# A change to a kernel

A Trainium2 kernel in raw Bass. Each change is traced through the code before it is run; then its result is given, and at the end why.

## The inputs

From the reference program:

~~~python
D_MODEL = 1024
BATCH = 1
SEQ = 512
DEPTH = 2
N_MIXERS = 2
N_A = (DEPTH + 1) // 2
N_B = DEPTH // 2
HG_EXPAND = 128
HG_HEADS = D_MODEL // 128
HG_FDIM = HG_HEADS * HG_EXPAND
HG_VDIM = D_MODEL // HG_HEADS
HG_CHUNK = 64
FOX_HEAD_DIM = 64
FOX_HEADS = D_MODEL // FOX_HEAD_DIM
FOX_BLOCK = 128
D_FF = 4 * D_MODEL
N_MOD = 6
EPS = 1e-6
kernel_name = "hybrid_hgrn2_fox_adaln_block"
_drawn_inputs = setup_inputs
def setup_inputs(seed: int = 0) -> dict:
    key = jax.random.key(seed)
    ks = jax.random.split(key, 20)
    D, F = D_MODEL, HG_FDIM
    nrm = jax.random.normal
    return {
        "x": nrm(ks[0], (BATCH, SEQ, D), jnp.float32),
        "c": nrm(ks[1], (BATCH, D), jnp.float32),
        "w_mod": nrm(ks[2], (DEPTH, D, N_MOD * D), jnp.float32) * (0.5 * D ** -0.5),
        "b_mod": nrm(ks[3], (DEPTH, N_MOD * D), jnp.float32) * 0.02,
        "norm1_w": 1.0 + 0.05 * nrm(ks[4], (DEPTH, D), jnp.float32),
        "norm2_w": 1.0 + 0.05 * nrm(ks[5], (DEPTH, D), jnp.float32),
        "hg_w_in": nrm(ks[6], (N_A, D, 2 * F + 2 * D), jnp.float32) * D ** -0.5,
        "hg_w_out": nrm(ks[7], (N_A, D, D), jnp.float32) * D ** -0.5,
        "hg_lb": 0.5 * nrm(ks[8], (DEPTH + 1, F), jnp.float32),
        "hg_gn_w": 1.0 + 0.05 * nrm(ks[9], (N_A, HG_VDIM), jnp.float32),
        "fox_w_in": nrm(ks[10], (N_B, D, 4 * D + FOX_HEADS), jnp.float32) * D ** -0.5,
        "fox_b_f": jax.random.uniform(ks[11], (N_B, FOX_HEADS), jnp.float32, 1.0, 4.0),
        "fox_qn_w": 1.0 + 0.05 * nrm(ks[12], (N_B, FOX_HEAD_DIM), jnp.float32),
        "fox_kn_w": 1.0 + 0.05 * nrm(ks[13], (N_B, FOX_HEAD_DIM), jnp.float32),
        "fox_w_out": nrm(ks[14], (N_B, D, D), jnp.float32) * D ** -0.5,
        "mlp_w1": nrm(ks[15], (DEPTH, D, D_FF), jnp.float32) * D ** -0.5,
        "mlp_w2": nrm(ks[16], (DEPTH, D_FF, D), jnp.float32) * D_FF ** -0.5,
        "final_w": 1.0 + 0.05 * nrm(ks[17], (D,), jnp.float32),
    }
def setup_inputs(seed=0):
    import zlib
    import numpy as np
    out = dict(_drawn_inputs(seed))
    spreads = {}
    factors = {'norm1_w': 3.949,
     'hg_lb': 8.0,
     'hg_gn_w': 4.854,
     'fox_qn_w': 21.494,
     'fox_kn_w': 8.0,
     'norm2_w': 4.5}
    for name, (base, spread) in spreads.items():
        noise = np.random.default_rng([zlib.crc32(name.encode()), seed]).standard_normal(out[name].shape)
        drawn = base * np.exp(spread * noise) if base else spread * noise
        out[name] = __import__('jax').numpy.asarray(drawn.astype(out[name].dtype))
    for name, factor in factors.items():
        out[name] = (out[name] * factor).astype(out[name].dtype)
    return out
~~~

## The kernel

This version passes the check below. Parts that the changes do not touch are left out, as marked.

~~~python
import numpy as np
import concourse.bass as bass
import concourse.mybir as mybir
from concourse.alu_op_type import AluOpType as ALU
from contextlib import ExitStack
F32 = mybir.dt.float32
F32R = mybir.dt.float32r
BF16 = mybir.dt.bfloat16
U8 = mybir.dt.uint8
ACT = mybir.ActivationFunctionType
AX = mybir.AxisListType
P = 128
T = 512
TT = T // P
D = 1024
KT = D // P
# ... lines 17 to 22 left out
GW = D // GROUPS
# ... lines 24 to 28 left out
C_N1, C_N2, C_FIN, C_LB, C_GN, C_QN, C_KN, C_BF, C_BMOD = 0, 16, 32, 40, 64, 65, 66, 67, 68
C_C = C_BMOD + 96
C_ALL = C_C + 8
SH1, SC1, G1, SH2, SC2, G2 = (8 * i for i in range(6))
MASKED = 8
# ... lines 34 to 39 stand in the diff
    with keep:
        def sem(name):
            return keep.enter_context(nc.semaphore(name))
        def sb(name, shape, dt, ctx=keep):
            return ctx.enter_context(nc.sbuf_tensor(name, shape, dt))
# ... lines 45 to 48 left out
        par = sb("par", [P, C_ALL], F32)
# ... lines 50 to 55 left out
        ident = sb("ident", [P, P], F32)
# ... lines 57 to 60 left out
        rst = sb("rst", [P, 64], F32)
        den = sb("den", [P, 64], F32)
        meand = sb("meand", [P, 2], F32)
        scr = [sb(f"scr{i}", [P, T], F32) for i in range(2)]
# ... lines 65 to 115 left out
        banks = keep.enter_context(nc.psum_tensor("bank03", [P, 4 * T], F32))
        c_bank = banks[:, 0:2 * T]
        ps = [banks[:, T * i:T * i + T] for i in range(4)]
        ps += [keep.enter_context(nc.psum_tensor(f"bank{i}", [P, T], F32)) for i in range(4, 8)]
# ... lines 120 to 137 left out
        x_sq, x_upd = sem("x_sq"), sem("x_upd")
        x_acc = sem("x_acc")
        pe_half = sem("pe_half")
        n_sum, n_var, n_rst, n_bc = (sem(n) for n in ("n_sum", "n_var", "n_rst", "n_bc"))
# ... lines 142 to 155 left out
        fss = sem("fss")
        f_gate = sem("f_gate")
        f_var, f_rst, f_nrm, f_tr, f_te, f_lo = (
            sem(n) for n in ("f_var", "f_rst", "f_nrm", "f_tr", "f_te", "f_lo"))
        s_pe, s_ns, s_p, s_n, s_tr, s_pt, s_pv, s_o = (
# ... lines 161 to 166 stand in the diff
        UPD_AT = [0, 12, 20, 30, 42, 50]
        SQ_AT = {1: 0, 2: 12, 3: 22, 4: 34}
        ADD_AT = {1: 0, 2: 9, 3: 16, 4: 25}
        SUMS_BANK = {1: (0, 6), 2: (2, 3), 3: (0, 6), 4: (2, 3)}
        SPREAD_BANK = {1: (4, 5), 2: (2, 3), 3: (4, 5), 4: (2, 3)}
        def from_w_out(n):
            return n in (1, 3)
        def part(th):
            return slice(TH * th, TH * th + TH)
        def norm_at(n, th):
            return 2 * n + th
        def h_at(n, th, k):
            return KT + 2 * KT * (n - 1) + KT * th + k + 1
        def squares_at(n, th):
            return SQ_AT[n] + ((8, 12) if from_w_out(n) else (8, 10))[th]
        def adds_at(n, th):
            return ADD_AT[n] + ((6, 9) if from_w_out(n) else (6, 7))[th]
        def t_buf(th, k):
            i = (KT * th + k) % 4
            return scr[i // 2][:, part(i % 2)]
# ... lines 187 to 217 left out
        V, S, G, PE = nc.vector, nc.scalar, nc.gpsimd, nc.tensor
# ... lines 219 to 222 left out
        def cols(t, i):
            return t[:, P * i:P * (i + 1)]
# ... lines 225 to 238 left out
        def _(sp):
            sp.dma_start(par[:, :], params).then_inc(par_in, 16)
            for i in range(4):
                sp.dma_start(x[:, 2 * i:2 * i + 2, :], x_t[:, 2 * i:2 * i + 2, :]).then_inc(x_in[i], 16)
            def first_rows(m):
                sp.dma_start(modf[:, m, :], mod_rows[m]).then_inc(modf_in[m], 16)
            def weight(quad, j):
                sp.dma_start(raw[:, j, :], stream[bass.ds(quad * 4 + j, 1)].rearrange("b p n -> (b p) n")
                             ).then_inc(raw_in[j], 16)
            def modulation(m, s):
                sp.wait_ge(mod_used, m - 1)
                sp.dma_start(mring[:, s, :], mod_rows[bass.ds(m + 16, 1)].rearrange("b p n -> (b p) n")
# ... lines 251 to 258 left out
            for j in range(4):
                sp.wait_ge(w_lo, j + 1)
                weight(1, j)
                if j < 2:
                    sp.dma_start(mring[:, j, :], mod_rows[16 + j]).then_inc(mod_in[j], 16)
                else:
                    modulation(j, j % 2)
            def both(first, end, ahead):
                with sp.Fori(first, end) as q:
                    for j in range(4):
                        sp.wait_ge(w_lo, (q - 1) * 4 + j + 1)
                        weight(q, j)
                        modulation((q - ahead) * 4 + j, j % 2)
            def alone(first, end):
                with sp.Fori(first, end) as q:
                    for j in range(4):
                        sp.wait_ge(w_lo, (q - 1) * 4 + j + 1)
                        weight(q, j)
            both(2, 9, 1)
            alone(9, 11)
# ... lines 279 to 288 stand in the diff
            def hi_ahead(quad, j):
                act.wait_ge(pe_blk, quad * 4 + j + 1)
                act.wait_ge(raw_in[j], quad * 16 + 32)
                S.activation(whi[:, j, :], raw[:, j, :], ACT.Copy).then_inc(w_hi, 1)
            def upper(n, th, first, end, h, shift):
                for k in range(first, end):
                    act.wait_ge(h_t, h_at(n, th, k))
                    S.activation(h[0][:, k, part(th)], t_buf(th, k), ACT.Identity,
                                 bias=mod[:, shift + k:shift + k + 1]).then_inc(h_hi, 1)
            def upper_32(n, first, end, h, shift):
                for k in range(first, end):
                    at = KT + POOL_LOWS * (n // 2) + k + 1
                    act.wait_ge(h_t, h_at(n, 0, k))
                    S.activation(t_buf(0, k), t_buf(0, k), ACT.Identity,
                                 bias=mod[:, shift + k:shift + k + 1]).then_inc(h_32, 1)
                    act.wait_ge(h_32, at)
                    S.activation(h[0][:, k, part(0)], t_buf(0, k), ACT.Copy).then_inc(h_hi, 1)
            def square(n, upd, i, add, t, cols_, dst):
                act.wait_ge(x_upd, upd)
                act.wait_ge(x_acc, add)
                S.activation(dst[:, cols_], x[:, t, cols_], ACT.Square).then_inc(x_sq, 1)
            def square_half(n, th, t):
# ... lines 311 to 313 left out
                square(n, upd, 0, add, t, part(th), sqb)
            act.wait_ge(par_in, 16)
            S.activation(csil[:, :], par[:, C_C:C_C + KT], ACT.Silu).then_inc(cact, 1)
            act.wait_ge(lb_mx, 1)
            S.activation(lbc[:, 24:48], lbc[:, 0:24], ACT.Exp).then_inc(lb_ex, 1)
            for i in range(4):
# ... lines 320 to 322 left out
                S.activation(scr[i % 2][:, :], x[:, 2 * i, :], ACT.Square).then_inc(sq0, 1)
                if i in (1, 2):
                    act.wait_ge(c_bc, 1)
                    S.activation(cb[:, T * (i - 1):T * i], ps[i - 1][:, :], ACT.Copy).then_inc(cb_in, 1)
            def first_hi(j):
                act.wait_ge(raw_in[j], 16)
                S.activation(whi[:, j, :], raw[:, j, :], ACT.Copy).then_inc(w_hi, 1)
            def upper_0(k):
# ... lines 331 to 336 left out
                S.activation(scr[k % 2][:, :], xn[:, k, :], ACT.Identity, scale=gain[:, k:k + 1],
                             bias=mod[:, SH1 + k:SH1 + k + 1]).then_inc(h_32, 1)
                act.wait_ge(h_32, k + 1)
                S.activation(h0[0][:, k, :], scr[k % 2][:, :], ACT.Copy).then_inc(h_hi, 1)
# ... lines 341 to 345 left out
            for k in range(1, KT):
                if k >= SCALES:
                    m = KT + k
                    act.wait_ge(scale_mul, k - SCALES + 1)
                    S.activation(modf[:, m, :], modf[:, m, :], ACT.Copy,
                                 accum_out=mod[:, m:m + 1]).then_inc(scale_sum, 1)
                upper_0(k)
            def odd_columns(g, j):
                act.wait_ge(qup, 18 * g + j + 1)
                S.activation(qx[:, j, :, P:QX],
                             second_halves(hq[:, j, :], 1).rearrange("p (t b) o -> p t (b o)", t=TT), ACT.Copy
                             ).then_inc(q_odd, 1)
            def hg_dense(s, b):
# ... lines 359 to 366 left out
                if b < 2:
                    S.activation(hgate[:, j, :], ps[6 + j][:, :], ACT.Silu).then_inc(ev_g, 1)
                elif b < 4:
                    if g:
                        act.wait_ge(lvl, 18 * s + 2)
                    S.activation(qx[:, j, :, 0:P], ps[4 + j][:, :].rearrange("p (t q) -> p t q", q=P), ACT.Silu).then_inc(ev_q, 1)
                elif b < 6:
                    S.activation(hf[:, at, :], ps[6 + j][:, :], ACT.Sigmoid)
                    S.activation(hk[:, at, :], ps[6 + j][:, :], ACT.Sigmoid, scale=-1.0).then_inc(ev_f, 1)
                elif b == 7:
                    for i in range(2):
                        S.activation(hv[:, 2 * i:2 * i + 2, GW * (g % 2):GW * (g % 2) + GW],
                                     ps[(4 if g else 2) + i][:, :].rearrange("p (t v) -> p t v", v=GW), ACT.Copy).then_inc(ev_v, 1)
# ... lines 380 to 385 left out
            def hg_core(s, slot):
                p0 = 2 * (s % 2)
                if slot == SPLITS - 1:
                    for j in range(GH):
                        act.wait_ge(lvl, 18 * s + 16 + 2)
                        S.activation(hf[:, p0 + j, :], level_bank(j)[:, :], ACT.Copy)
                        S.activation(hk[:, p0 + j, 256:512], ps[1][:, 256 * j:256 * j + 256], ACT.Copy).then_inc(off, 1)
                elif slot == SPLITS:
                    for j in range(GH):
                        act.wait_ge(o_pe, 2 * s + j + 1)
                        S.activation(hk[:, p0 + j, :], ps[3 - j][:, :], ACT.Square)
                        S.activation(hq[:, j, :], ps[3 - j][:, :], ACT.Copy).then_inc(o_ev, 1)
                elif slot == SPLITS + 2:
                    for j in range(GH):
                        act.wait_ge(y_t, 2 * s + j + 1)
                        S.activation(y0[0][:, 2 * s + j, :], scr[j][:, :], ACT.Copy).then_inc(y_hi, 1)
# ... lines 402 to 408 left out
            def turnover(n, q0, h, shift):
# ... lines 410 to 424 left out
                if from_w_out(n):
# ... lines 426 to 433 left out
                    upper_32(n, 4, POOL_LOWS, h, shift)
                    square_half(n, 1, 7)
                    upper(n, 0, POOL_LOWS, KT, h, shift)
                    hi_ahead(q0, 3)
                    upper(n, 1, 0, KT, h, shift)
# ... lines 439 to 446 stand in the diff
                    hi_ahead(q0, 1)
                    upper(n, 0, 0, 3, h, shift)
                    hi_ahead(q0, 2)
                    upper(n, 0, 3, 6, h, shift)
                    square_half(n, 1, 7)
# ... lines 452 to 454 left out
            def mlp(layer, a, h, shift):
                base = layer * LAYER_QUADS + Q_MLP
                for half in range(2):
                    with act.Fori(0, 4) as q:
                        for j in range(4):
# ... lines 460 to 463 left out
                            S.activation(scr[j % 2][:, :], ps[j][:, :], ACT.Relu).then_inc(ff_r, 1)
                            hi_ahead(q + base + 8 * half, j)
                            act.wait_ge(ff_sq, ff_n + 1)
                            S.activation(tile(a[0], q * 4 + j), scr[j % 2][:, :], ACT.Copy).then_inc(ff_hi, 1)
                    if layer == 0 and half:
                        act.wait_ge(wf_in, 16)
                        S.activation(wfs[0][:, :], wf[:, :], ACT.Copy).then_inc(f_w, 1)
# ... lines 471 to 481 left out
            def fox_evict(s, b):
                n = 4 * L + 6 + 8 * s + b
                g = s + 1
                what, j, bank = dense_of(s, b)
                act.wait_ge(pe_blk, n + 1)
                if what == "g":
                    S.activation(gs[:, j, :], ps[bank + j][:, :], ACT.Copy).then_inc(fx_g, 1)
                elif what in "qk" and j:
                    w = "qk".index(what)
                    for i in range(2):
# ... lines 492 to 496 left out
                        S.activation((sqb, acc)[i][:, :], ps[bank + i][:, :], ACT.Square)
                        S.activation(qkt[w][:, 2 * i:2 * i + 2, :],
                                     ps[bank + i][:, :].rearrange("p (t v) -> p t v", v=GW),
                                     ACT.Copy).then_inc(fx_q, 1)
                elif what == "v" and j:
                    for i in range(2):
                        S.activation(vt[:, 2 * i:2 * i + 2, GW * (g % 2):GW * (g % 2) + GW],
                                     ps[bank + i][:, :].rearrange("p (t v) -> p t v", v=GW), ACT.Copy).then_inc(fx_v, 1)
# ... lines 505 to 507 left out
            def exponents(s, u):
# ... lines 509 to 512 left out
                S.activation(prob[:, u % 2, 0:n], scr[u % 2][:, 0:n], ACT.Exp, scale=-1.0,
                             bias=small[:, c:c + 1], accum_out=den[:, c:c + 1]).then_inc(s_p, 1)
            def gates(s):
                act.wait_ge(fx_g, 2 * s + 2)
                S.activation(gs[:, :, :], gs[:, :, :], ACT.Sigmoid).then_inc(f_gate, 1)
            def turned_out(s, f, w):
                act.wait_ge(f_tr, turns_done(s, f, w))
                S.activation(qk_hi[w][:, f, :], ps[turn_bank(s, f, w)][:, :], ACT.Copy,
                             scale=(qkw[:, 0:1], par[:, C_KN:C_KN + 1])[w]).then_inc(f_te, 1)
            def y_upper(s):
                for f in range(2):
                    act.wait_ge(fy_t, 2 * s + f + 1)
                    S.activation(y1[0][:, 2 * s + f, :], (acc, sqb)[f][:, :], ACT.Copy).then_inc(fy_hi, 1)
# ... lines 526 to 529 left out
            S.activation(gs[:, 0, :], ps[0][:, :], ACT.Abs, bias=par[:, C_BF:C_BF + 1]).then_inc(ac, 1)
            act.wait_ge(ac, 1)
            S.activation(gs[:, 0, :], gs[:, 0, :], ACT.Exp, scale=-1.0).then_inc(ac, 1)
            act.wait_ge(ac, 2)
            S.activation(gs[:, 0, :], gs[:, 0, :], ACT.Ln, bias=1.0).then_inc(f_ln, 1)
# ... lines 535 to 570 left out
        def _(pool):
            G.memset(ident[:, :], 0.0).then_inc(gp, 1)
            G.memset(mhalf[:, :], -0.5).then_inc(gp, 1)
# ... lines 574 to 579 left out
            G.tensor_copy(identb[:, :], ident[:, :]).then_inc(gp, 1)
            G.memset(causal[:, :], 0.0).then_inc(gp, 1)
# ... lines 582 to 585 left out
            G.memset(dots[:, 0:1], 0.0).then_inc(consts, 1)
            at_gp = [6]
            def mask(lv):
# ... lines 589 to 594 left out
                G.memset(v[:, :, 1, :], 1.0).then_inc(gp, 1)
# ... lines 596 to 599 left out
                G.affine_select(out=v[:, :, 1, :], in_=v[:, :, 1, :], compare_op=ALU.is_gt, fill=0.0,
                                base=m, pattern=[[2 * m, nb], [0, m]], channel_multiplier=-1).then_inc(gp, 1)
                pool.wait_ge(gp, n + 3)
                G.tensor_copy(masks[:, lv, :], mtmp[:, :]).then_inc(gp, 1)
# ... lines 604 to 606 left out
            def lo(quad_plus, j):
                pool.wait_ge(w_hi, quad_plus * 4 + j + 1)
                G.tensor_tensor(wlo[:, j, :], raw[:, j, :], whi[:, j, :].bitcast(F32), ALU.subtract).then_inc(w_lo, 1)
            def root(ready, ready_at, n, done, at=0):
                pool.wait_ge(ready, ready_at)
                G.tensor_tensor(rst[:, at:at + n], ssq[:, at:at + n], mhalf[:, 0:n], ALU.pow).then_inc(done, 1)
            pool.wait_ge(n_var, 1)
            for i in (0, 2):
                ins = G.tensor_tensor(rst[:, i:i + 2], ssq[:, i:i + 2], mhalf[:, 0:2], ALU.pow)
# ... lines 616 to 620 left out
            for k in range(SCALES, KT):
                pool.wait_ge(modf_in[KT + k], 16)
                G.tensor_tensor(modf[:, KT + k, :], modf[:, KT + k, :], cb[:, :], ALU.mult).then_inc(scale_mul, 1)
# ... lines 624 to 626 left out
            G.memset(mtmp[:, 0:1], 0.0).then_inc(masked, 1)
            for s in range(GROUPS):
                p0 = 2 * (s % 2)
                for slot in range(len(ENDS[s])):
                    if slot < SPLITS - 1:
                        lv, m = slot + 1, 1 << slot
                        shape = [P, T // (2 * m), m]
                        for j in range(GH):
# ... lines 635 to 638 left out
                            G.tensor_tensor(kv[:, :, 0, :], kv[:, :, 0, :], tv[:, :, 1, 0:1].broadcast_to(shape),
                                            ALU.mult).then_inc(kup if last else kread, 1)
                            if not last:
                                pool.wait_ge(kread, 14 * s + 2 * slot + j + 1)
                                pool.wait_ge(qup, 18 * s + 2 * lv + j + 1)
                                G.tensor_tensor(tv[:, :, 0, 0], tv[:, :, 0, 0], tv[:, :, 1, 0],
                                                ALU.mult).then_inc(kup, 1)
                    if slot == SPLITS + 1:
                        root(g_var, s + 1, 4 * GH, g_rst)
            def half_root(n, th):
                root(n_var, norm_at(n, th), 2, n_rst, 2 * th)
            def lower_tokens(n, h):
                for k in range(POOL_LOWS):
                    pool.wait_ge(h_hi, h_at(n, 0, k))
                    G.tensor_tensor(h[1][:, k, part(0)], t_buf(0, k), h[0][:, k, part(0)].bitcast(F32),
# ... lines 654 to 660 left out
                for w in range(2):
                    for i in range(2):
                        root(f_var, 4 * s + 2 * w + i + 1, 8, f_rst, 16 * w + 8 * i)
            half_root(3, 0)
            lower_tokens(3, h3)
# ... lines 666 to 671 stand in the diff
                pe.wait_ge(w_hi, quad * 4 + j + 1)
                pe.wait_ge(w_lo, quad * 4 + j + 1)
            def product(out, w, k, hh, first, last):
                wh, wl = whi[:, w, P * k:P * k + P], wlo[:, w, P * k:P * k + P]
                PE.matmul(out, wh, hh[0], start=first, stop=False)
                PE.matmul(out, wh, hh[1], start=False, stop=False)
                return PE.matmul(out, wl, hh[0], start=False, stop=last)
            def feature_block(quad, j, bank, h, k0=0, first=True, last=True):
                split(quad, j)
                for k in range(KT):
                    mm = product(ps[bank][:, :], j, k, [h[0][:, k0 + k, :], h[1][:, k0 + k, :]],
                                 first and k == 0, last and k == KT - 1)
                mm.then_inc(pe_blk, 1)
            def half_block(quad, j, out, h, th, k0=0, first=True, last=True, between=None):
                if th == 0:
                    split(quad, j)
                for k in range(KT):
                    mm = product(out[:, part(th)], j, k, [h[0][:, k0 + k, part(th)], h[1][:, k0 + k, part(th)]],
                                 first and k == 0, last and k == KT - 1)
                    if between is not None and k in between:
                        between[k]()
                return mm
            def spread_c():
                pe.wait_ge(cact, 1)
                for k in range(KT):
                    mm = PE.transpose(cols(ps[k // 4], k % 4), csil[:, k:k + 1].broadcast_to([P, P]), ident[:, :])
                mm.then_inc(c_bc, 1)
            def norm_0():
                sums = NORM0_BANKS[0]
                for i in range(4):
                    pe.wait_ge(add0, i + 1)
                    for t in range(TT):
                        mm = PE.matmul(sums[:, t:t + 1], cols((sqb, acc)[i % 2], t), meand[:, 0:1],
                                       start=i == 0 and t == 0, stop=i == 3, skip_group_check=True)
                    mm.then_inc(sq0_used if i < 3 else n_sum, 1)
            def spread_0():
                pe.wait_ge(n_rst, 1)
                for t in range(TT):
# ... lines 710 to 721 stand in the diff
                mm.then_inc(n_sum, 1)
            def spread(n, th):
                bank = ps[SPREAD_BANK[n][th]]
                pe.wait_ge(n_rst, norm_at(n, th))
                if from_w_out(n) and th == 0:
                    pe.wait_ge(x_upd, UPD_AT[3 * (n > 2)] + 9)
                for i in range(2):
                    mm = PE.transpose(cols(bank, i), rst[:, 2 * th + i:2 * th + i + 1].broadcast_to([P, P]), ident[:, :])
                mm.then_inc(n_bc, 1)
# ... lines 731 to 734 left out
            def half_feature(n, half, bank, h, between=None):
                if half == 0:
                    split(n // 4, n % 4)
                for k in range(4 * half, 4 * half + 4):
                    mm = product(ps[bank][:, :], n % 4, k, [h[0][:, k, :], h[1][:, k, :]], k == 0, k == KT - 1)
                    if between is not None and k == 4 * half + 1:
                        between()
                if half:
                    mm.then_inc(pe_blk, 1)
            def quarter_token(n, quarter, bank, h, between=None):
# ... lines 745 to 747 left out
                for k in (2 * quarter, 2 * quarter + 1):
                    w0 = slice(GW * (k % 4), GW * (k % 4) + GW)
                    for t in range(TT):
                        o = ps[bank + t // 2][:, GW * (t % 2):GW * (t % 2) + GW]
                        hh, hl = cols(h[0][:, k, :], t), cols(h[1][:, k, :], t)
                        PE.matmul(o, hh, whi[:, j, w0], start=k == 0 and t % 2 == 0, stop=False, skip_group_check=True)
                        PE.matmul(o, hl, whi[:, j, w0], start=False, stop=False, skip_group_check=True)
                        mm = PE.matmul(o, hh, wlo[:, j, w0], start=False, stop=k == KT - 1, skip_group_check=True)
                    if between is not None and k == 2 * quarter:
                        between()
# ... lines 758 to 860 left out
            def w_out(quad, y, y_done, upd0, n):
# ... lines 862 to 868 left out
                for j in range(4):
                    pe.wait_ge(x_upd, upd0 + j + 1)
                    between = {0: {5: lambda: sums(n, 0)}, 1: {2: lambda: spread(n, 0)}}.get(j)
                    half_block(quad + 1, j, ps[4 + j], y, 1, between=between).then_inc(pe_blk, 1)
# ... lines 873 to 885 left out
            def mlp(layer, h, a, n):
                base = layer * LAYER_QUADS + Q_MLP
                for half in range(2):
                    first = 0
                    if half == 0:
                        for th in range(2):
                            for pair in range(2):
                                for k in range(KT):
                                    if pair == 0:
                                        pe.wait_ge(h_lo, h_at(n, th, k))
                                    for j in (2 * pair, 2 * pair + 1):
                                        if th == 0 and k == 0:
                                            split(base, j)
                                        mm = product(ps[j][:, part(th)], j, k, [h[0][:, k, part(th)], h[1][:, k, part(th)]],
# ... lines 900 to 902 left out
                                    if th == 0 and k == (5, 3)[pair]:
                                        (sums, spread)[pair](n, 1)
# ... lines 905 to 914 left out
                                pe.wait_ge(ff_lo, 32 * layer + 16 * half + KT * (j + 1))
                            feature_block(q + base + 8 * half + 4, j, 4 + j // 2, a, k0=KT * (j % 2),
                                          first=j % 2 == 0, last=j % 2 == 1)
                quad, n = base + 15, 2 * layer + 2
                for th in range(2):
# ... lines 920 to 925 stand in the diff
                            mm.then_inc(pe_blk, 1)
                        elif j % 2:
                            mm.then_inc(pe_half, 1)
            w_out(Q_OUT, y0, (y_lo, KT), 0, 1)
            mlp(0, h1, a0, 1)
            L = LAYER_QUADS
            def fox_half(s, i, between=None):
                b, half = i // 2, i % 2
                n, g = 4 * L + 6 + 8 * s + b, s + 1
                what, j, bank = dense_of(s, b)
# ... lines 936 to 950 left out
                if what == "g":
                    half_feature(n, half, bank + j, h2, between)
                else:
                    quarter_token(n, 2 * j + half, bank, h2, between)
            def turn(s, f, w):
                bank = ps[turn_bank(s, f, w)]
# ... lines 957 to 969 left out
                for t in range(TT):
                    mm = PE.transpose(cols(bank, t), cols(qkt[w][:, t, :], f), ident[:, :])
                mm.then_inc(f_tr, 1)
            def scores(s, pair):
# ... lines 974 to 980 left out
                for m, (q, k) in enumerate(((qk_hi[0], qk_hi[1]), (qk_hi[0], qk_lo[1]), (qk_lo[0], qk_hi[1]))):
                    for b in range(2):
                        head = slice(DH * b, DH * b + DH)
                        PE.matmul(ps[3 * b][:, 0:n], q[head, f, P * i:P * i + P], k[head, f, 0:n],
                                  start=m == 0, stop=False, skip_group_check=True)
                for b in range(2):
                    PE.matmul(ps[3 * b][:, n - P:n], identb[:, :], causal[:, :],
# ... lines 988 to 998 left out
            def values(s, pair):
# ... lines 1000 to 1007 left out
                for t in range(i + 1):
                    for b in range(2):
                        v0 = GW * (s % 2) + DH * (2 * f + b)
                        mm = PE.matmul(ps[2][DH * b:DH * b + DH, P * i:P * i + P], vt[:, t, v0:v0 + DH],
                                       cols(pT[:, b, :], t), start=t == 0, stop=t == i, skip_group_check=True)
                mm.then_inc(s_pv, 1)
            def token_half(n, bank, th, k):
# ... lines 1015 to 1018 left out
                for t in (2 * th, 2 * th + 1):
                    o = ps[bank + th][:, GW * (t % 2):GW * (t % 2) + GW]
                    hh, hl = cols(h2[0][:, k, :], t), cols(h2[1][:, k, :], t)
                    PE.matmul(o, hh, whi[:, j, w0], start=k == 0 and t % 2 == 0, stop=False, skip_group_check=True)
                    PE.matmul(o, hl, whi[:, j, w0], start=False, stop=False, skip_group_check=True)
                    mm = PE.matmul(o, hh, wlo[:, j, w0], start=False, stop=k == KT - 1, skip_group_check=True)
# ... lines 1025 to 1027 left out
            for th in range(2):
                for k in range(KT):
                    pe.wait_ge(h_lo, h_at(2, th, k))
                    token_half(4 * L, 4, th, k)
                    wh, wl = cols(wfs[0], k), cols(wfs[1], k)
                    PE.matmul(ps[0][:, part(th)], wh, h2[0][:, k, part(th)], start=k == 0, stop=False)
                    PE.matmul(ps[0][:, part(th)], wh, h2[1][:, k, part(th)], start=False, stop=False)
                    mm = PE.matmul(ps[0][:, part(th)], wl, h2[0][:, k, part(th)], start=False, stop=k == KT - 1)
                    if th == 0 and k == 3:
                        sums(2, 1)
# ... lines 1038 to 1050 left out
            for s in range(GROUPS):
                for u in range(UNITS):
# ... lines 1053 to 1056 left out
                    between = None
                    if turn_of(s, u):
                        def between():
                            turn(*turn_of(s, u))
                    if s == u == 0:
                        fox_half(0, 0, between)
                    transposes(s, u)
                    for i in FHALVES[s][u] if s or u else ():
                        fox_half(s, i, between)
# ... lines 1066 to 1069 left out
                            pe.wait_ge(fx_g, 2 * GROUPS)
                        w_out_begin(L + Q_OUT, y1, done, done + FPIECES[u])
                        done += FPIECES[u]
                    if u % 2:
                        values(s, u // 2)
# ... lines 1075 to 1081 stand in the diff
            chain = [0]
            def link(ins):
                chain[0] += 1
                ins.then_inc(dv, 1)
                dve.wait_ge(dv, chain[0])
            def eps_var(bank_cols, n, at=0):
                return V.tensor_scalar(ssq[:, at:at + n], bank_cols, EPS, None, ALU.add)
            def normed_0(k):
                return V.tensor_tensor(xn[:, k, :], x[:, k, :], NORM0_BANKS[1][:, :], ALU.mult)
            def lower_0(k):
                dve.wait_ge(h_hi, k + 1)
                V.tensor_tensor(h0[1][:, k, :], scr[k % 2][:, :], h0[0][:, k, :].bitcast(F32),
                                ALU.subtract).then_inc(h_lo, 1)
            def variance(n, th):
                dve.wait_ge(n_sum, norm_at(n, th))
                eps_var(ps[SUMS_BANK[n][th]][:, 0:2], 2, 2 * th).then_inc(n_var, 1)
            def scaled_tokens(n, th, first, end):
                if first == 0:
                    dve.wait_ge(n_bc, norm_at(n, th))
                for k in range(first, end):
                    if KT * th + k >= 4:
                        dve.wait_ge(h_lo, h_at(n, th, k) - 4)
                    V.scalar_tensor_tensor(out=t_buf(th, k), in0=x[:, k, part(th)],
                                           scalar=gain[:, KT * n + k:KT * n + k + 1],
                                           in1=ps[SPREAD_BANK[n][th]][:, 0:TH], op0=ALU.mult, op1=ALU.mult).then_inc(h_t, 1)
# ... lines 1107 to 1109 left out
            def lower_tokens(n, th, first, end, h, shift):
                for k in range(first, end):
                    dve.wait_ge(h_hi, h_at(n, th, k))
                    V.scalar_tensor_tensor(out=h[1][:, k, part(th)], in0=t_buf(th, k),
                                           scalar=mod[:, shift + k:shift + k + 1],
                                           in1=h[0][:, k, part(th)].bitcast(F32), op0=ALU.add,
                                           op1=ALU.subtract).then_inc(h_lo, 1)
            def modulation(mq, j):
# ... lines 1118 to 1121 left out
                V.tensor_tensor_reduce(out=mring[:, s, :], in0=mring[:, s, :], in1=cb[:, :], scale=1.0, scalar=0.0,
                                       op0=ALU.mult, op1=ALU.add, accum_out=dots[:, j:j + 1]).then_inc(mod_used, 1)
# ... lines 1124 to 1131 left out
            def add_bias(lo_, hi_):
                link(V.tensor_tensor(mod[:, lo_:hi_], mod[:, lo_:hi_], par[:, C_BMOD + lo_:C_BMOD + hi_], ALU.add))
            def gains(i, norm_col, scale_col):
                link(V.scalar_tensor_tensor(out=gain[:, KT * i:KT * i + KT], in0=mod[:, scale_col:scale_col + KT],
                                            scalar=1.0, in1=par[:, norm_col:norm_col + KT],
                                            op0=ALU.add, op1=ALU.mult))
# ... lines 1138 to 1141 left out
            lb = [par[:, C_LB + KT * i:C_LB + KT * i + KT] for i in range(3)]
# ... lines 1143 to 1147 left out
            V.tensor_scalar(qkw[:, :], par[:, C_QN:C_QN + 1], DH ** -0.5, None, ALU.mult)
# ... lines 1149 to 1155 left out
            for i in range(4):
# ... lines 1157 to 1162 left out
                V.tensor_tensor(b, b, scr[i % 2][:, :], ALU.add).then_inc(add0, 1)
# ... lines 1164 to 1178 left out
            dve.wait_ge(n_bc, 1)
# ... lines 1180 to 1197 left out
            def hg_dense(s, b):
                n, g, j = 6 + 8 * s + b, s + 1, b % 2
                if b in (4, 5):
# ... lines 1201 to 1205 left out
                    V.tensor_scalar(hk[:, at, :], hk[:, at, :], lbc[:, 8 + c:9 + c], None, ALU.mult).then_inc(kf, 1)
                    dve.wait_ge(ev_q, 2 * g + j + 1)
                    dve.wait_ge(kf, 2 * g + j + 1)
                    V.tensor_tensor(hq[:, j, :].rearrange("p (t q) -> p t q", q=P), qx[:, j, :, 0:P],
                                    hf[:, at, :].rearrange("p (t q) -> p t q", q=P), ALU.mult).then_inc(qup, 1)
# ... lines 1211 to 1218 left out
            def hg_core(s, slot):
                p0 = 2 * (s % 2)
                lv, m = slot + 1, 1 << slot
                for j in range(GH):
                    q, f = hq[:, j, :], hf[:, p0 + j, :]
                    if slot < SPLITS - 1:
# ... lines 1225 to 1232 left out
                        V.tensor_tensor(qv[:, :, 1, :], qv[:, :, 1, :],
                                        tv[:, :, 0, 0:1].broadcast_to([P, T // (2 * m), m]), ALU.mult).then_inc(qup, 1)
# ... lines 1235 to 1246 left out
                    elif slot == SPLITS:
                        dve.wait_ge(o_ev, 2 * s + j + 1)
                        dve.wait_ge(ev_g, 2 * s + j + 1)
                        V.tensor_tensor(hgate[:, j, :], hgate[:, j, :], q, ALU.mult).then_inc(hgo, 1)
# ... lines 1251 to 1253 left out
                elif slot == SPLITS + 2:
                    for j in range(GH):
# ... lines 1256 to 1259 left out
                        V.scalar_tensor_tensor(out=scr[j][:, :], in0=hgate[:, j, :], scalar=par[:, C_GN:C_GN + 1],
                                               in1=ps[1 + 2 * j][:, :], op0=ALU.mult, op1=ALU.mult).then_inc(y_t, 1)
# ... lines 1262 to 1284 left out
            def update(t, bank, cols_, gate):
                V.scalar_tensor_tensor(out=x[:, t, cols_], in0=ps[bank][:, cols_], scalar=mod[:, gate + t:gate + t + 1],
                                       in1=x[:, t, cols_], op0=ALU.mult, op1=ALU.add).then_inc(x_upd, 1)
            def added(square_at, cols_):
                dve.wait_ge(x_sq, square_at)
                V.tensor_tensor(acc[:, cols_], acc[:, cols_], sqb[:, cols_], ALU.add).then_inc(x_acc, 1)
            def turnover(n, q0, gate, half0, h, shift):
# ... lines 1292 to 1301 left out
                for t in range(full_, KT):
                    dve.wait_ge(pe_half, half0 + t - full_ + 1)
                    update(t, t - full_, part(0), gate)
                    if t < KT - 1:
                        added(SQ_AT[n] + t + 1, part(0))
                def second_update(t):
                    dve.wait_ge(pe_blk, 4 * q0 + per * (t + 1))
                    update(t, (4 if from_w_out(n) else 6) + t - full_, part(1), gate)
                def second_added(t):
                    if t < KT - 1:
                        added(SQ_AT[n] + KT + t - full_ + 1, part(1))
# ... lines 1313 to 1352 left out
                    second(7)
                    normed_tokens(n, 0, 6, KT, h, shift)
                    low_of(7)
                variance(n, 1)
                for k in range(0, KT, 2):
# ... lines 1358 to 1364 stand in the diff
            def first_part(q0, gate, start_at):
                with dve.Fori(0, 4) as q:
                    for j in range(0, 4, 2):
                        n = q * 2 + j // 2
                        dve.wait_ge(pe_blk, (q + q0) * 4 + j + 2)
                        V.scalar_tensor_tensor(out=tile(x, n), in0=ps[4 + j // 2][:, :], scalar=col(mod, n + gate),
                                               in1=tile(x, n), op0=ALU.mult, op1=ALU.add).then_inc(x_upd, 1)
# ... lines 1372 to 1383 left out
            def mlp(layer, a, gate, half0, h, shift):
                base = layer * LAYER_QUADS + Q_MLP
                for half in range(2):
                    with dve.Fori(0, 4) as q:
                        for j in range(4):
                            n = q * 4 + (32 * layer + 16 * half + j)
                            dve.wait_ge(ff_r, n + 1)
                            V.tensor_tensor(scr[j % 2][:, :], scr[j % 2][:, :], scr[j % 2][:, :], ALU.mult).then_inc(ff_sq, 1)
# ... lines 1392 to 1395 left out
                            V.tensor_tensor(tile(a[1], q * 4 + j), scr[j % 2][:, :], tile(a[0], q * 4 + j).bitcast(F32),
# ... lines 1397 to 1408 left out
            def sums(g, w):
                for i in range(2):
                    dve.wait_ge(fx_q, 4 * g + 2 * w + i + 1)
                    V.tensor_reduce(out=ssq[:, 16 * w + 8 * i:16 * w + 8 * i + 8],
                                    in_=(sqb, acc)[i][:, :].rearrange("p (a d) -> p a d", d=DH), axis=AX.X,
                                    op=ALU.add).then_inc(fss, 1)
                    dve.wait_ge(fss, 4 * g + 2 * w + i + 1)
                    at = slice(16 * w + 8 * i, 16 * w + 8 * i + 8)
                    V.tensor_scalar(ssq[:, at], ssq[:, at], 1.0 / DH, EPS, ALU.mult, ALU.add).then_inc(f_var, 1)
            def normed(g, w):
                for i in range(2):
                    dve.wait_ge(f_rst, 4 * g + 2 * w + i + 1)
                    v = qkt[w][:, 2 * i:2 * i + 2, :].rearrange("p t (a d) -> p (t a) d", d=DH)
                    V.tensor_tensor(v, v, rst[:, 16 * w + 8 * i:16 * w + 8 * i + 8].unsqueeze(2).broadcast_to([P, 8, DH]),
                                    ALU.mult).then_inc(f_nrm, 1)
# ... lines 1424 to 1450 left out
            def scaled(c):
# ... lines 1452 to 1456 left out
                V.tensor_scalar(prob[:, u % 2, 0:n], prob[:, u % 2, 0:n], over, None, ALU.mult).then_inc(s_n, 1)
# ... lines 1458 to 1460 left out
            def gated(s):
                dve.wait_ge(f_gate, s + 1)
                for f in range(2):
                    if f:
                        dve.wait_ge(s_pv, UNITS // 2 * s + 2 * TT)
                    V.tensor_tensor((acc, sqb)[f][:, :], (ot, ps[2])[f][:, :], gs[:, f, :], ALU.mult).then_inc(fy_t, 1)
# ... lines 1467 to 1477 left out
            V.tensor_tensor_scan(out=gs[:, 1, :], data0=prob[:, 0, :], data1=scr[1][:, :], initial=0.0,
                                 op0=ALU.mult, op1=ALU.add).then_inc(f_out, 1)
# ... lines 1480 to 1527 left out
def _laid_out(i):
    def feature_block(w, n):
        return w[:, P * n:P * n + P].reshape(KT, P, P).transpose(1, 0, 2).reshape(P, D)
    def token_blocks(w, c0):
        part = w[:, c0:c0 + GW].reshape(2, 4, P, GW).transpose(0, 2, 1, 3)
# ... lines 1533 to 1587 left out
    args.append(nc.dram_tensor("out_t", (P, KT, T), F32, kind="ExternalOutput").ap())
# ... lines 1589 to 1592 left out
~~~

## The check

Each version is built for the chip and then run in the instruction-level simulator with its race detector on. The run must end, and the outputs must be finite and agree with the reference within bounds. A version can fail by a data race, a semaphore race, a deadlock, NaN or inf, wrong values, a read of memory that it has not written, or a refusal by the build. The simulator fills memory that was never written with NaN and refuses most reads of bytes that still belong to an earlier tile.

## Change 1, to the kernel above

~~~diff
--- before.py
+++ after.py
@@ -34,6 +34,7 @@
 SPLITS = 9
 SCALES = 3
 POOL_LOWS = 6
+POOL_LAST = 2
 QX = P + P // 2
 def build(nc, x_t, stream, mod_rows, w_forget, params, out_t):
     keep = ExitStack()
@@ -161,6 +162,7 @@
             sem(n) for n in ("s_pe", "s_ns", "s_p", "s_n", "s_tr", "s_pt", "s_pv", "s_o"))
         fy_t, fy_hi, fy_lo = (sem(n) for n in ("fy_t", "fy_hi", "fy_lo"))
         out_t_ready, out_done = sem("out_t_ready"), sem("out_done")
+        last_bc, out_first = sem("last_bc"), sem("out_first")
         TH = T // 2
         NORM0_BANKS = ps[2:4]
         OUT_UPD, MLP_UPD, LAST_UPD = 12, 8, 10
@@ -279,10 +281,18 @@
             both(11, 23, 3)
             sp.dma_start(wf[:, :], w_forget).then_inc(wf_in, 16)
             alone(23, QUADS)
-            for th in range(2):
-                for k in range(0, KT, 2):
-                    sp.wait_ge(out_t_ready, KT * th + k + 2)
-                    sp.dma_start(out_t[:, k:k + 2, part(th)], x[:, k:k + 2, part(th)]).then_inc(out_done, 16)
+            def store(k, th):
+                sp.dma_start(out_t[:, k:k + 2, part(th)], x[:, k:k + 2, part(th)]).then_inc(out_done, 16)
+            for k in range(0, KT, 2):
+                sp.wait_ge(out_t_ready, k + 2)
+                store(k, 0)
+            for k in range(POOL_LAST, KT - 2, 2):
+                sp.wait_ge(out_t_ready, KT + k + 2 - POOL_LAST)
+                store(k, 1)
+            sp.wait_ge(out_first, POOL_LAST)
+            store(0, 1)
+            sp.wait_ge(out_t_ready, 2 * KT - POOL_LAST)
+            store(KT - 2, 1)
             sp.wait_ge(out_done, 16 * KT)
         @block.scalar
         def _(act):
@@ -439,8 +449,13 @@
                     return
                 else:
                     if n == 4:
+                        for k in range(POOL_LAST):
+                            S.activation(x[:, k, part(1)], x[:, k, part(1)], ACT.Copy,
+                                         scale=par[:, C_FIN + k:C_FIN + k + 1])
                         square_half(n, 1, 6)
                         square_half(n, 1, 7)
+                        act.wait_ge(n_bc, norm_at(4, 1))
+                        S.activation(scr[0][:, part(1)], ps[SPREAD_BANK[4][1]][:, 0:TH], ACT.Copy).then_inc(last_bc, 1)
                         return
                     hi_ahead(q0, 0)
                     square_half(n, 1, 6)
@@ -666,6 +681,9 @@
             half_root(3, 1)
             half_root(4, 0)
             half_root(4, 1)
+            pool.wait_ge(last_bc, 1)
+            for k in range(POOL_LAST):
+                G.tensor_tensor(x[:, k, part(1)], x[:, k, part(1)], scr[0][:, part(1)], ALU.mult).then_inc(out_first, 1)
         @block.tensor
         def _(pe):
             def split(quad, j):
@@ -710,12 +728,17 @@
                     mm = PE.transpose(cols(NORM0_BANKS[1], t), rst[:, t:t + 1].broadcast_to([P, P]), ident[:, :])
                 mm.then_inc(n_bc, 1)
             def sums(n, th):
+                first_sums(n, th)
+                last_sums(n, th)
+            def first_sums(n, th):
                 bank = ps[SUMS_BANK[n][th]]
                 pe.wait_ge(x_acc, adds_at(n, th))
-                pe.wait_ge(x_sq, squares_at(n, th))
                 for i in range(2):
                     PE.matmul(bank[:, i:i + 1], cols(acc, 2 * th + i), meand[:, 0:1], start=i == 0, stop=False,
                               skip_group_check=True)
+            def last_sums(n, th):
+                bank = ps[SUMS_BANK[n][th]]
+                pe.wait_ge(x_sq, squares_at(n, th))
                 for i in range(2):
                     mm = PE.matmul(bank[:, i:i + 1], cols(sqb, 2 * th + i), meand[:, 0:1], start=False, stop=True,
                                    skip_group_check=True)
@@ -920,6 +943,8 @@
                     for j in range(4):
                         out = ps[(0, 6)[th] + j // 2]
                         between = {0: {5: lambda: sums(n, 0)}, 1: {5: lambda: spread(n, 0)}}.get(j) if th else None
+                        if th and j == 3 and n == 4:
+                            between = {3: lambda: first_sums(4, 1)}
                         mm = half_block(quad, j, out, a, th, k0=KT * (j % 2), first=j % 2 == 0, last=j % 2 == 1,
                                         between=between)
                         if th:
@@ -1075,7 +1100,7 @@
             w_out_begin(L + Q_OUT, y1, done, 4 * EARLY)
             w_out(L + Q_OUT, y1, (fy_lo, KT), UPD_AT[3], 3)
             mlp(1, h3, a1, 3)
-            sums(4, 1)
+            last_sums(4, 1)
             spread(4, 1)
         @block.vector
         def _(dve):
@@ -1358,7 +1383,7 @@
                     normed_tokens(n, 1, k, k + 2, h, shift)
             def finished(th):
                 dve.wait_ge(n_bc, norm_at(4, th))
-                for k in range(KT):
+                for k in range(POOL_LAST * th, KT):
                     V.scalar_tensor_tensor(out=x[:, k, part(th)], in0=x[:, k, part(th)],
                                            scalar=par[:, C_FIN + k:C_FIN + k + 1],
                                            in1=ps[SPREAD_BANK[4][th]][:, 0:TH], op0=ALU.mult, op1=ALU.mult).then_inc(out_t_ready, 1)
~~~

### Trace

1. The hunks, in order.
 - `POOL_LAST = 2` is a new constant.
 - Semaphores `last_bc` and `out_first` are new.
 - SP stores: the second-half stores become tiles 2-3, 4-5, then 0-1 (on `out_first`), then 6-7.
 - ACT, n == 4: tiles 0 and 1 of `x`, `part(1)`, are scaled in place. After the squares, `ps[SPREAD_BANK[4][1]]` is copied into `scr[0][:, part(1)]`.
 - Pool: two in-place multiplies of `x[:, k, part(1)]` by `scr[0][:, part(1)]`.
 - PE: `sums` is split into `first_sums` and `last_sums`. `first_sums(4, 1)` moves into the last `half_block`, and `last_sums(4, 1)` takes the place of `sums(4, 1)` before `spread(4, 1)`.
 - DVE: `finished(1)` starts at k = 2.

2. Store counts. `finished(0)` gives 8 increments of `out_t_ready` and `finished(1)` gives 6, total 14. The first loop waits 2, 4, 6, 8. The second has k = 2 and 4, so it waits 8+2+2-2 = 10 and then 12. Value 10 means tiles 2 and 3 of the second half are written, and 12 means 4 and 5. The last wait is 16-2 = 14, covering tiles 6 and 7. `out_first` reaches 2 from Pool, so both tiles are done before `store(0, 1)`. Stores number 4+2+1+1 = 8, and `out_done` reaches 128 = 16*KT. Each column range is stored once. This closes.

3. Does the ACT scaling of `x[:, 0:2, part(1)]` meet a pending access? Those tiles received their last residual update from DVE, and ACT's `square` waits `x_upd` before squaring each. The scaling follows those squares on ACT, and ACT's later squares wait `x_acc`, which DVE raises only after waiting for those squares' `x_sq`. `finished(0)` and the stores of half 0 touch only columns 0..255, and the later updates concern tiles 6 and 7. `finished(1)` no longer touches tiles 0 and 1. The statistics therefore use unscaled values and the output uses scaled ones. The added instructions carry no `x_sq` increment, so `squares_at(4, 1)` = 34+10 = 44 stays valid. `par` is an old input, and a `[P, 1]` scale on a Copy is an ordinary ACT operand.

4. Does Pool see the scaled tiles? `last_bc` rides on the ACT copy, issued after the scalings on the FIFO engine, and an engine-attached increment fires on completion. Pool waits `last_bc` 1, then reads `x` and `scr[0]`, both SBUF, which is legal. The two multiplies touch different tiles, with no Pool-to-Pool dependency. The product is x * final weight * rstd, as before up to rounding order.

5. Is `scr[0][:, part(1)]` free? Its late users are the MLP relu, square, upper copy and low part: ACT and DVE. The ACT copy waits `n_bc` 9, reached only after DVE's `variance(4, 1)`, Pool's root and the PE spread. DVE runs `variance(4, 1)` after its MLP work, so the old reads are over. `half_root` reads `ssq`, not `scr`. The Pool `lower_tokens(3, h3)` reads `part(0)` buffers only. This closes.

6. `first_sums(4, 1)`: bank `SUMS_BANK[4][1]` = 3. It is issued at th = 1, j = 3, after k = 3, while the open product group is in `ps[6 + 1]` = bank 7. Its `start=True` clears bits only in bank 3. `sums(4, 0)` and `spread(4, 0)` use bank 2, the half-0 outputs use banks 0 and 1. The last earlier reader of bank 3 is ACT's relu eviction. PE has since waited `ff_lo` up to 32+16+16 = 64, which follows that eviction through ACT and DVE. `last_sums` then adds to columns 0 and 1 with `start=False`, with nothing in bank 3 between. The value is unchanged.

7. Can its wait deadlock? `adds_at(4, 1)` = 25+7 = 32. The seven adds are tiles 1..5, tile 6 `part(0)` and tile 6 `part(1)`. The last needs the tile 6 second-half update, which needs the `pe_blk` increment of j = 1, already issued before j = 3. ACT's square 6 precedes square 7. Only a DVE order that put the update of tile 7 before the add of tile 6 would close a cycle, since that update needs j = 3. The n = 4 order is in omitted lines, so this is open and no fault is shown. `acc` `part(1)` receives no later add, so the early read is stable.

8. `last_sums` waits `x_sq` 44, the square of tile 7's second half in `sqb`. `n_sum` is incremented once per `sums`, as before. `spread(4, 1)` waits `n_rst` 9 and transposes into bank 3, after DVE's variance read. For the other norms, the split only moves the `x_sq` wait behind two matmuls that read `acc`, whose own wait stands before them. No fault.

9. Who reads bank 3 after `spread(4, 1)`? DVE: `dve.wait_ge(n_bc, norm_at(4, th))` with value 9, then six `scalar_tensor_tensor` with `in1=ps[SPREAD_BANK[4][th]][:, 0:TH]`. ACT: `act.wait_ge(n_bc, norm_at(4, 1))`, also 9, then `S.activation(scr[0][:, part(1)], ps[SPREAD_BANK[4][1]][:, 0:TH], ACT.Copy)`. Both read bank 3, all four quadrants, the same 256 columns. Is either ordered after the other? `last_bc` is waited on by Pool alone. DVE's `out_t_ready` is waited on by SP alone. ACT's square 7 comes before `n_bc` 9 and does not order the copy. Nothing orders the two reads, and one increment releases both.

10. Is a read against a read harmless? For plain bytes it is. For PSUM, the Trainium skill on PSUM says that two different engines on one bank and quadrant at once collide, ScalarE-read with VectorE-read included, with an error and wrong reader data. The overlap is likely, because both engines wait for the same event. The printed kernel otherwise keeps such readers apart: halves sit in separate banks, and ACT does both reads of a bank itself in the `hk`/`hq`, `hf`/`hk` and `qkt` evictions. Whether the detector applies the bank rule to two reads is not printed.

11. Weighing. Counts, buffer lifetimes, accumulation and output values hold. The hidden DVE order leaves a small deadlock doubt. The strongest finding is the unordered ACT and DVE read of bank 3 after `n_bc` 9, a PSUM bank conflict. The forecast is a bank conflict reported as a race; if the detector ignores two reads, the version should pass.

Verdict before the run: it fails with a data race (chance of passing: 46 in 100).

### Result

The version failed with a data race.

~~~text
PsumBankConflict: PSUM bank conflict (core 0): Activation READ(bank03) and the earlier DVE READ(bank03) both use PSUM bank 3, partitions 0-31, and nothing orders them: the earlier instruction is DVE instruction #1436 and engine Activation is only synchronized with DVE instructions through #1430.
Prior Instruction I-11791 : DVE TensorScalarPtr out=[dt.float32@x_set+3840:[[4096, 128], [1, 256]]] in=[dt.float32@x_set+3840:[[4096, 128], [1, 256]], dt.float32@par_set+39:[[172, 128], [1, 1]], dt.float32@bank03_set+1536:[[2048, 128], [1, 256]]] op0=AluOpType.mult reverse0=False op1=AluOpType.mult reverse1=False apply_transpose=False is_tensor_scalar_addr=False is_scalar_tensor_tensor=True is_tensor_tensor_scan=False negate_second_output=False  update:S[out_t_ready]++1
Current Instruction I-2039 : ACT Activation wait:S[n_bc]>=9 out=[dt.float32@scr0_set+256:[[512, 128], [1, 256]]] in=[dt.float32@bank03_set+1536:[[2048, 128], [1, 256]], 0, 1, 0] func=ActivationFunctionType.Copy  update:S[last_bc]++1
~~~

## Trying a fix

Step 9 found it: ACT's I-2039 copy and DVE #1436, I-11791, `finished(1)` at k = 7, both read bank 3. ACT is synchronized through #1430, six short. Holding DVE until `last_bc` orders all six reads after the copy and preserves Pool's overlap with DVE.

~~~diff
--- before.py
+++ after.py
@@ -1384,4 +1384,6 @@
             def finished(th):
                 dve.wait_ge(n_bc, norm_at(4, th))
+                if th:
+                    dve.wait_ge(last_bc, 1)
                 for k in range(POOL_LAST * th, KT):
                     V.scalar_tensor_tensor(out=x[:, k, part(th)], in0=x[:, k, part(th)],
~~~

`last_bc` rises when the ACT copy completes, so no second-half DVE read of bank 3 can meet it, and Pool still waits for the same value 1. The copy needs only earlier DVE work and `n_bc` 9, so the new wait should close no cycle. Store counts and values stay unchanged. The remaining risk is a hidden fault in the Pool multiplies or the late stores, whose orders appear complete. Chance of passing: 92 in 100.

The patched version passed the check.

The run confirms the cause: with DVE's second-half reads held behind `last_bc` the check passes, though no chip ran it. The patch cures the fault with the one order that was missing. It gives up the overlap of the ACT copy with DVE's six multiplies, while Pool's two multiplies may still run beside them. The new wait closes no cycle, and no hidden fault appeared.

## Why change 1 failed

The deciding rule, in the message and on the Trainium skill's PSUM page, is that two engines must be ordered on one bank and quadrant, reads included. Before the change DVE alone read the second half's broadcast, so these lines needed no such order. The page measured ScalarE-read with VectorE-read on trn2 raising `PSUM_COLLISION`, with colliding readers mostly getting wrong data, so on a chip the output would be at risk wherever the two reads overlap in time.

The trace in hindsight. The forecast was right, and by the right cause: steps 9 and 10 decided it, and both hold. Step 10's open point, whether the detector applies the bank rule to two reads, is settled: it does. Step 5 has one false sentence: Pool's `lower_tokens(3, h3)` does not read only `part(0)` buffers. `t_buf(0, 1)` and `t_buf(0, 5)` are both `scr[0][:, part(1)]`, the very buffer in question, and only the `h` slices are `part(0)` for every k. The buffer is free all the same, because those reads come before `half_root(4, 1)` in Pool's program, and `n_bc` 9 comes only after that root's `n_rst` 9. Step 7's deadlock doubt rested on the left-out DVE order for n == 4. The patched version keeps `between = {3: lambda: first_sums(4, 1)}` and ends, so that wait closes no cycle there. The counts recompute: 14 for `out_t_ready`, 128 for `out_done`, 44 for `x_sq`, 32 for `x_acc`, 9 for `n_bc`.

To carry over. When work on a PSUM result is divided between two engines, check what orders their accesses to the same bank and quadrant; one semaphore that releases both gives no order between them. Two reads need an order, or different banks or quadrants, just as a write and a read do.
